# A change to a kernel

A Trainium2 kernel in Tile for eight cores. Each change is traced through the code before it is run; then its result is given, and at the end why.

## The inputs

From the reference program:

~~~python
D_MODEL = 2048
BATCH = 1
SEQ = 512
DEPTH = 1
BRANCH_W = D_MODEL // 2
HEAD_DIM = 128
N_HEADS_A = BRANCH_W // HEAD_DIM
DH_A = HEAD_DIM // 2
DV_A = HEAD_DIM
N_HEADS_B = BRANCH_W // HEAD_DIM
N_KV_B = N_HEADS_B // 4
GROUP_B = N_HEADS_B // N_KV_B
DH_B = HEAD_DIM
ROPE_THETA = 10000.0
GRID_W = 64
Q_BLOCK = 128
EPS = 1e-6
COL_SIZES = (
    N_HEADS_A * 2 * DH_A,
    N_HEADS_A * 2 * DH_A,
    N_HEADS_A * DV_A,
    BRANCH_W,
    N_HEADS_B * DH_B,
    N_KV_B * DH_B,
    N_KV_B * DH_B,
    BRANCH_W,
    D_MODEL,
    D_MODEL,
)
COL_TOTAL = int(sum(COL_SIZES))
SPLIT_POINTS = tuple(int(c) for c in np.cumsum(COL_SIZES)[:-1])
kernel_name = "hybrid_gated_diffattn_axialgqa_block"
_drawn_inputs = setup_float32
def setup_float32(seed: int = 0) -> dict:
    key = jax.random.key(0)
    ks = jax.random.split(key, 16)
    f32 = jnp.float32
    x = jax.random.normal(ks[0], (BATCH, SEQ, D_MODEL), f32)
    norm_g = 1.0 + 0.01 * jax.random.normal(ks[1], (DEPTH, D_MODEL), f32)
    w_in = jax.random.normal(ks[2], (DEPTH, D_MODEL, COL_TOTAL), f32) * D_MODEL ** -0.5
    lambda_q1 = 0.1 * jax.random.normal(ks[3], (DEPTH, DH_A), f32)
    lambda_k1 = 0.1 * jax.random.normal(ks[4], (DEPTH, DH_A), f32)
    lambda_q2 = 0.1 * jax.random.normal(ks[5], (DEPTH, DH_A), f32)
    lambda_k2 = 0.1 * jax.random.normal(ks[6], (DEPTH, DH_A), f32)
    subln_g = 1.0 + 0.01 * jax.random.normal(ks[7], (DEPTH, DV_A), f32)
    q_norm_g = 1.0 + 0.01 * jax.random.normal(ks[8], (DEPTH, DH_B), f32)
    k_norm_g = 1.0 + 0.01 * jax.random.normal(ks[9], (DEPTH, DH_B), f32)
    w_out_a = jax.random.normal(ks[10], (DEPTH, BRANCH_W, D_MODEL), f32) * BRANCH_W ** -0.5
    w_out_b = jax.random.normal(ks[11], (DEPTH, BRANCH_W, D_MODEL), f32) * BRANCH_W ** -0.5
    w_o = jax.random.normal(ks[12], (DEPTH, D_MODEL, D_MODEL), f32) * D_MODEL ** -0.5
    final_g = 1.0 + 0.01 * jax.random.normal(ks[13], (D_MODEL,), f32)
    return {"x": x, "norm_g": norm_g, "w_in": w_in,
            "lambda_q1": lambda_q1, "lambda_k1": lambda_k1,
            "lambda_q2": lambda_q2, "lambda_k2": lambda_k2,
            "subln_g": subln_g, "q_norm_g": q_norm_g, "k_norm_g": k_norm_g,
            "w_out_a": w_out_a, "w_out_b": w_out_b, "w_o": w_o, "final_g": final_g}
def setup_float32(seed=0):
    import zlib
    import numpy as np
    out = dict(_drawn_inputs(seed))
    spreads = {}
    factors = {'norm_g': 8.0,
     'lambda_q1': 8.0,
     'lambda_k1': 5.961,
     'lambda_q2': 8.0,
     'lambda_k2': 2.728,
     'subln_g': 8.0,
     'q_norm_g': 8.0,
     'k_norm_g': 8.0,
     'final_g': 5.551}
    for name, (base, spread) in spreads.items():
        noise = np.random.default_rng([zlib.crc32(name.encode()), seed]).standard_normal(out[name].shape)
        drawn = base * np.exp(spread * noise) if base else spread * noise
        out[name] = __import__('jax').numpy.asarray(drawn.astype(out[name].dtype))
    for name, factor in factors.items():
        out[name] = (out[name] * factor).astype(out[name].dtype)
    return out
def setup_inputs():
    return {k: jnp.asarray(v).astype(jnp.bfloat16) for k, v in setup_float32(0).items()}
~~~

## The kernel

This version passes the check below. Lines that stand in the diff are not repeated here, as marked.

~~~python
import numpy as np
from concourse import mybir
import concourse.bass as bass
from concourse.masks import make_identity
BF = mybir.dt.bfloat16
F16 = mybir.dt.float16
F32 = mybir.dt.float32
I32 = mybir.dt.int32
AF = mybir.ActivationFunctionType
OP = mybir.AluOpType
AX = mybir.AxisListType
EPS = 1e-6
GROUPS = [list(range(8))]
def input_shard_spec():
    return {}
def _tables():
    inv = 1.0 / (10000.0 ** (np.arange(0, 64, 2, dtype=np.float32) / np.float32(64)))
    s = np.arange(512, dtype=np.float32)
    angs = [s[:, None] * inv, np.floor(s / 64)[:, None] * inv, (s % 64)[:, None] * inv]
    cos = np.concatenate([np.concatenate([np.cos(a), np.cos(a)], 1) for a in angs], 1)
    sin = np.concatenate([np.concatenate([-np.sin(a), np.sin(a)], 1) for a in angs], 1)
    both = np.stack([cos, sin], 1).reshape(4, 128, 2, 192).transpose(1, 2, 0, 3)
    return np.ascontiguousarray(both.reshape(128, 2 * 4 * 192)).astype(np.float16)
def kernel(tc, ins, outs):
    nc = tc.nc
    x, w = ins["x"], ins["w_in"]
    tab = nc.inline_tensor(_tables(), name="ropetab")
    out = outs[0]
    pid_sp = nc.sync.partition_id()
    o128 = nc.sync.snap(pid_sp * 128)
    o64 = nc.sync.snap(pid_sp * 64)
    o256 = nc.sync.snap(pid_sp * 256)
    g2 = nc.vector.snap((nc.vector.partition_id() // 4) * 2)
# ... lines 34 to 39 stand in the diff
            if bufs:
                kw = dict(bufs=bufs, tag=tag or name)
            return sb.tile(shape, dt, name=name, **kw)
        def acc(name, tag="f"):
# ... lines 44 to 61 stand in the diff
            y = t([128, n], F32, tagp + "_y")
            q = t([128, n], F32, tagp + "_q")
            nc.vector.tensor_scalar(v[:], src, scale, EPS, op0=OP.mult, op1=OP.add)
            nc.vector.tensor_scalar(h[:], v[:], -0.5, None, op0=OP.mult)
            nc.vector.tensor_scalar(
                y[:].bitcast(I32), v[:].bitcast(I32), 1, None, op0=OP.logical_shift_right
            )
            nc.vector.tensor_scalar(
                y[:].bitcast(I32), y[:].bitcast(I32), -1.0, float(0x5F3759DF),
                op0=OP.mult, op1=OP.add,
            )
            for it in range(2):
                nc.vector.tensor_tensor(q[:], y[:], y[:], op=OP.mult)
                nc.vector.tensor_tensor(q[:], q[:], h[:], op=OP.mult)
                nc.vector.scalar_tensor_tensor(
                    dst if it == 1 else y[:], q[:], 1.5, y[:], op0=OP.add, op1=OP.mult
                )
        xt = t([128, 4, 2048], BF, "xt", bufs=1, tag="xm")
        gn16 = t([16, 128], BF, "gn16")
        w1 = t([128, 16, 4, 128], BF, "w1", bufs=1, tag="w1")
        wkv = t([128, 16, 64], BF, "wkv")
        wz = t([128, 16, 2, 128], BF, "wz", bufs=1, tag="wz")
        wg = t([128, 16, 2, 256], BF, "wg")
        woa = t([128, 8, 256], BF, "woa")
        wob = t([128, 8, 256], BF, "wob")
        wo = t([128, 16, 256], BF, "wo")
        rt = t([128, 2, 4, 192], F16, "rt", bufs=1, tag="rt")
        lam4 = t([128, 4, 64], BF, "lam4")
        gq = t([128, 128], BF, "gq")
        gk = t([128, 128], BF, "gk")
        gs = t([128, 128], BF, "gs")
        gf = t([128, 256], BF, "gf")
        xr = x[0].rearrange("(s p) d -> p s d", p=128)
        wr = w[0].rearrange("(k p) c -> p k c", p=128)
        def load_x(c):
            nc.sync.dma_start(
                out=xt[:, :, c * 256:(c + 1) * 256], in_=xr[:, :, c * 256:(c + 1) * 256]
            )
        def load_gate(j, base, kk, n):
            ks = slice(n * kk, n * kk + n)
            nc.sync.dma_start(out=wg[:, ks, j, :], in_=wr[:, ks, bass.ds(o256 + base, 256)])
        load_x(0)
        nc.scalar.dma_start(out=gn16[:], in_=ins["norm_g"][0].rearrange("(k p) -> k p", p=128))
        load_x(1)
        for c in range(8):
            ks = slice(2 * c, 2 * c + 2)
            if c > 1:
                load_x(c)
            if c % 2 == 0:
                load_gate(0, 6656, c // 2, 4)
            for j, base in enumerate((0, 1024, 4096, 2048)):
                nc.sync.dma_start(
                    out=w1[:, ks, j, :], in_=wr[:, ks, bass.ds(o128 + base, 128)]
                )
            if c % 2 == 0:
                ks = slice(2 * c, 2 * c + 4)
                nc.sync.dma_start(out=wkv[:, ks, :], in_=wr[:, ks, bass.ds(o64 + 5120, 64)])
            if c == 4:
                nc.sync.dma_start(out=rt[:], in_=tab[:, :].rearrange("p (a s c) -> p a s c", a=2, s=4))
                for tl, n in ((gq, "q_norm_g"), (gk, "k_norm_g"), (gs, "subln_g")):
                    nc.sync.dma_start(out=tl[:], in_=ins[n][0].partition_broadcast(128))
        for j, n in enumerate(("lambda_q1", "lambda_k1", "lambda_q2", "lambda_k2")):
            nc.sync.dma_start(out=lam4[:, j, :], in_=ins[n][0].partition_broadcast(128))
        for kk in range(4):
            for j, base in enumerate((3072, 5632)):
                ks = slice(4 * kk, 4 * kk + 4)
                nc.sync.dma_start(
                    out=wz[:, ks, j, :], in_=wr[:, ks, bass.ds(o128 + base, 128)]
                )
        for kk in range(4):
            load_gate(1, 8704, kk, 4)
        for tl, n in ((woa, "w_out_a"), (wob, "w_out_b")):
            nc.sync.dma_start(
                out=tl[:],
                in_=ins[n][0].rearrange("(k p) c -> p k c", p=128)[:, :, bass.ds(o256, 256)],
            )
        for kk in range(2):
            ks = slice(8 * kk, 8 * kk + 8)
            nc.sync.dma_start(
                out=wo[:, ks, :],
                in_=ins["w_o"][0].rearrange("(k p) c -> p k c", p=128)[:, ks, bass.ds(o256, 256)],
            )
        xres = t([128, 4, 256], BF, "xres", bufs=1, tag="rt")
        nc.sync.dma_start(out=xres[:], in_=xr[:, :, bass.ds(o256, 256)])
        nc.sync.dma_start(
            out=gf[:], in_=ins["final_g"][bass.ds(o256, 256)].partition_broadcast(128)
        )
        idb = t([128, 128], BF, "idb")
        idh = t([128, 128], F16, "idh")
        onesh = t([128, 128], F16, "onesh")
        epst = t([128, 1], F32, "epst")
# ... lines 153 to 178 stand in the diff
                    gpa[c][:], wg[:, k, 0, c * 128:(c + 1) * 128], xT[:, k, :],
                    start=(k == 0), stop=(k == 15),
                )
        def proj_kv(k, s):
            nc.tensor.matmul(
                kvp[:, s * 64:(s + 1) * 64], xT[:, k, s * 128:(s + 1) * 128], wkv[:, k, :],
                start=(k == 0 and s == 0), stop=(k == 15), skip_group_check=True,
            )
        def proj(k, s):
            nc.tensor.matmul(
                qkv[s][:], xT[:, k, s * 128:(s + 1) * 128], w1[:, k].rearrange("p a b -> p (a b)"),
                start=(k == 0), stop=(k == 15),
# ... lines 191 to 221 stand in the diff
        rsqrt(rstd[:], sst[:], 4, 1.0 / 2048, "rx")
        hrstd = t([128, 4], F32, "hrstd")
        nc.vector.tensor_scalar(hrstd[:], rstd[:], 0.5, None, op0=OP.mult)
# ... lines 225 to 235 stand in the diff
        nc.vector.reduce_sum(lsum[:], lprod[:], axis=AX.X)
        lexp = t([128, 2], F32, "lexp")
        nc.scalar.activation(lexp[:], lsum[:], AF.Exp)
        nlam = t([128, 1], F32, "nlam")
        nc.vector.scalar_tensor_tensor(
            nlam[:], lexp[:, 1:2], -0.2, lexp[:, 0:1], op0=OP.add, op1=OP.subtract
        )
        tabf = t([128, 2, 4, 384], F16, "tabf")
        tabk = t([128, 2, 4, 128], F16, "tabk")
        def swapped(ap):
            return ap.rearrange("p (b h f) -> p b h f", h=2, f=32)[:, :, ::-1, :]
        def blocks(ap):
            return ap.rearrange("p (b h f) -> p b h f", h=2, f=32)
        gsw = t([128, 2, 128], BF, "gsw")
        for j, g in enumerate((gq, gk)):
            nc.gpsimd.tensor_copy(blocks(gsw[:, j, :]), swapped(g[:]))
        for a in range(2):
            nc.gpsimd.tensor_copy(
                tabf[:, a, :, 0:256].rearrange("p s (b c) -> p s b c", b=4),
                rt[:, a, :, 0:64].unsqueeze(2).to_broadcast([128, 4, 4, 64]),
            )
            for j, dst, g in ((0, tabf[:, a, :, 256:384], gq), (1, tabk[:, a], gk)):
                gg = g[:] if a == 0 else gsw[:, j, :]
                nc.gpsimd.tensor_tensor(
# ... lines 260 to 270 stand in the diff
        mallt = t([128, 2, 8, 512], BF, "mallt", bufs=1, tag="xm")
        mall = [mallt[:, h] for h in range(2)]
        fallt = t([128, 4, 8, 258], BF, "fallt")
        def send(cc, j, dst, src):
            inc = cc.remote_dma_broadcast_einops(
# ... lines 276 to 317 stand in the diff
                    nc.tensor.matmul(
# ... lines 319 to 339 stand in the diff
                    nc.tensor.matmul(
# ... lines 341 to 434 stand in the diff
                jo = t([128, 128], BF, "jo", bufs=2)
                nc.scalar.activation(jo[:], oA[:, q * 128:(q + 1) * 128], AF.Square, accum_out=so[:, q:q + 1])
            ro = t([128, 4], F32, "ro")
            ri = t([128, 4], F32, "ri")
            sn = t([128, 4], F32, "sn")
            nc.vector.reciprocal(ri[:], denA[:, :, 0])
            nc.vector.tensor_tensor(sn[:], ri[:], ri[:], op=OP.mult)
            nc.vector.tensor_tensor(sn[:], sn[:], so[:], op=OP.mult)
            rsqrt(ro[:], sn[:], 4, 1.0 / 128, "ro")
            nc.vector.tensor_tensor(ro[:], ro[:], ri[:], op=OP.mult)
# ... lines 445 to 478 stand in the diff
                for b, (wt, oall) in enumerate(((woa, oallA), (wob, oallB))):
                    y = acc(f"y{h}{b}", "fs"[b])
                    for c in range(2):
                        for k in range(8):
                            nc.tensor.matmul(
                                y[:, c * 256:(c + 1) * 256], wt[:, k, c * 128:(c + 1) * 128],
                                oall[:, k, hs], start=(k == 0), stop=(k == 7),
                            )
                    m = t([128, 2, 256], BF, f"m{b}", bufs=2)
                    nc.vector.scalar_tensor_tensor(
                        m[:], thg[:, b, :, hs], 1.0, y[:].rearrange("p (c s) -> p c s", c=2),
                        op0=OP.add, op1=OP.mult,
                    )
                    ys.append(m)
                mT = t([128, 512], BF, "mT", bufs=2)
                nc.vector.tensor_tensor(
                    mT[:], ys[0][:].rearrange("p c s -> p (c s)"), ys[1][:].rearrange("p c s -> p (c s)"), op=OP.add
                )
                send(cc, 3 + h, mall[h], mT[:])
            ots = t([128, 2, 8, 256], BF, "ots", bufs=1, tag="wz")
            for s in range(4):
                h, sl = s // 2, s % 2
                yo = acc(f"yo{s}")
                for k in range(16):
                    lo = (k % 2) * 256 + sl * 128
                    nc.tensor.matmul(
                        yo[:, 0:256], mall[h][:, k // 2, lo:lo + 128],
                        wo[:, k, :], start=(k == 0), stop=(k == 15),
                    )
                fin = t([128, 258], BF, "fin", bufs=2)
                xn = t([128, 256], F32, "xn", bufs=2)
                nc.vector.scalar_tensor_tensor(
                    xn[:], yo[:, 0:256], 0.5, xres[:, s, :], op0=OP.mult, op1=OP.add
                )
                jf = t([128, 256], BF, "jf", bufs=2)
                fsq = t([128, 1], F32, "fsq", bufs=2)
                nc.scalar.activation(jf[:], xn[:], AF.Square, accum_out=fsq[:])
                nc.vector.tensor_tensor(fin[:, 0:256], xn[:], gf[:], op=OP.mult)
                nc.vector.tensor_copy(fin[:, 256:257], fsq[:])
                nc.vector.tensor_tensor(fin[:, 257:258], fsq[:], fin[:, 256:257], op=OP.subtract)
                fall = fallt[:, s]
                send(cc, 5 + s, fall, fin[:])
                fs = t([128, 1], F32, f"fs{s}")
                nc.vector.reduce_sum(fs[:], fall[:, :, 256:258], axis=AX.XY)
                fr = t([128, 1], F32, f"fr{s}")
                nc.scalar.activation(fr[:], fs[:], AF.Sqrt, bias=epst[:], scale=1.0 / 2048)
                nc.vector.reciprocal(fr[:], fr[:])
                ot = ots[:, s % 2]
                nc.vector.tensor_scalar(ot, fall[:, :, 0:256], fr[:], None, op0=OP.mult)
                nc.sync.dma_start(
                    out=out[0, s * 128:(s + 1) * 128, :], in_=ot.rearrange("p r c -> p (r c)")
                )
~~~

## The check

Each version is built for the chip and then run in the instruction-level simulator with its race detector on. The run must end, and the outputs must be finite and agree with the reference within bounds. A version can fail by a data race, a semaphore race, a deadlock, NaN or inf, wrong values, a read of memory that it has not written, or a refusal by the build. The simulator fills memory that was never written with NaN and refuses most reads of bytes that still belong to an earlier tile. Tile gives a tile its slot at its first write; tiles of one tag take their slots in the order in which the code first writes them, while other ready work may be reordered; a deadlock over slots is found when the kernel is built.

## Change 1, to the kernel above

~~~diff
--- before.py
+++ after.py
@@ -34,6 +34,7 @@
     with (
         tc.sbuf_pool(name="sb", bufs=1) as sb,
         tc.psum_pool(name="ps", bufs=1) as ps,
+        tc.manual_schedule(engines={mybir.EngineType.PE}),
     ):
         def t(shape, dt, name, bufs=None, tag=None):
             kw = {}
@@ -44,18 +45,10 @@
             return ps.tile([128, 512], F32, name=name, tag=tag, bufs=2)
         def po(name, shape=(128, 512)):
             return ps.tile(list(shape), F32, name=name, tag="o", bufs=2)
-        halves = []
         turn = [0]
-        def tp_bank(tag):
-            b = ps.tile([128, 2, 4, 128], BF, name="tpb_" + tag, tag=tag, bufs=1)
-            halves.extend([b[:, 0], b[:, 1]])
-        def tp(dt, name):
-            h = halves[turn[0] % len(halves)]
+        def bank(name):
             turn[0] += 1
-            return h if dt == BF else h.bitcast(dt)
-        tp_bank("tp")
-        def kv_bank(name):
-            return ps.tile([128, 512], F32, name=name, tag="kv", bufs=1)
+            return ps.tile([128, 512], F32, name=name, tag=("tp", "kv")[turn[0] % 2], bufs=1)
         def rsqrt(dst, src, n, scale, tagp):
             v = t([128, n], F32, tagp + "_v")
             h = t([128, n], F32, tagp + "_h")
@@ -153,26 +146,33 @@
         nc.vector.memset(epst[:], EPS)
         warm = t([128, 512], BF, "warm", bufs=1, tag="junk")
         nc.vector.memset(warm[:], 0.0)
-        wp = kv_bank("wp")
-        for i in range(9):
+        wp = bank("wp")
+        for i in range(8):
             nc.tensor.matmul(wp[:], warm[:, 0:128], warm[:], start=True, stop=True)
         make_identity(nc, idb[:])
         nc.vector.tensor_copy(idh[:], idb[:])
         nc.vector.memset(onesh[:], 1.0)
-        gT_ps = tp(BF, "gT_ps")
-        nc.tensor.transpose(gT_ps[:, 0, 0:16], gn16[:], idb[0:16, 0:16])
+        xpb = bank("xpb")[:].bitcast(BF).rearrange("p (h s c) -> p h s c", h=2, s=4)
+        nc.tensor.transpose(xpb[:, 1, 3, 0:16], gn16[:], idb[0:16, 0:16])
         gT = t([128, 16], F32, "gT")
-        nc.vector.tensor_copy(gT[:], gT_ps[:, 0, 0:16])
+        nc.vector.tensor_copy(gT[:], xpb[:, 1, 3, 0:16])
         xT = t([128, 16, 512], F16, "xT")
         qkv = [acc(f"qkv{s}", "sf"[s % 2]) for s in range(4)]
-        kvp = kv_bank("kvp")
+        kvp = bank("kvp")
         gpa = [po(f"gpa{c}") for c in range(2)]
+        junk = t([128, 512], BF, "junk", bufs=1, tag="junk")
+        ss = t([128, 4, 4], F32, "ss")
         def xpose(k):
-            p = tp(BF, f"xp{k}")
-            for s in range(4):
-                nc.tensor.transpose(p[:, s, :], xt[:, s, k * 128:(k + 1) * 128], idb[:])
-            src = p.rearrange("p a b -> p (a b)")
+            for s in range(4):
+                nc.tensor.transpose(xpb[:, k % 2, s, :], xt[:, s, k * 128:(k + 1) * 128], idb[:])
+            src = xpb[:, k % 2].rearrange("p a b -> p (a b)")
             nc.vector.tensor_scalar(xT[:, k, :], src, gT[:, k:k + 1], None, op0=OP.mult)
+            if k % 4 == 3:
+                for s in range(4):
+                    nc.scalar.activation(
+                        junk[:], xt[:, s, (k - 3) * 128:(k + 1) * 128], AF.Square,
+                        accum_out=ss[:, s, k // 4:k // 4 + 1],
+                    )
         def proj_gate(k):
             for c in range(2):
                 nc.tensor.matmul(
@@ -191,31 +191,18 @@
             )
         TAIL = 12
         xpose(0)
+        xpose(1)
+        done = 2
         for k in range(TAIL):
-            xpose(k + 1)
             proj_gate(k)
             for s in range(4):
                 proj(k, s)
             for s in range(4):
                 proj_kv(k, s)
-        for k in range(TAIL, 16):
-            if k < 15:
-                xpose(k + 1)
-            for s in range(4):
-                proj_kv(k, s)
-        for s in range(4):
-            for k in range(TAIL, 16):
-                proj(k, s)
-        for k in range(TAIL, 16):
-            proj_gate(k)
-        junk = t([128, 512], BF, "junk", bufs=1, tag="junk")
-        ss = t([128, 4, 4], F32, "ss")
-        for h in range(4):
-            for s in range(4):
-                nc.scalar.activation(
-                    junk[:], xt[:, s, h * 512:(h + 1) * 512], AF.Square,
-                    accum_out=ss[:, s, h:h + 1],
-                )
+            for _ in range(2 if k >= 8 else 1):
+                if done < 16:
+                    xpose(done)
+                    done += 1
         sst = t([128, 4], F32, "sst")
         nc.vector.reduce_sum(sst[:], ss[:], axis=AX.X)
         rstd = t([128, 4], F32, "rstd")
@@ -225,11 +212,6 @@
         dgr = t([128, 4, 128], F16, "dgr")
         for s in range(4):
             nc.vector.tensor_scalar(dgr[:, s, :], idh[:], rstd[:, s:s + 1], None, op0=OP.mult)
-        rbp = kv_bank("rbp")
-        for s in range(4):
-            nc.tensor.matmul(rbp[:, s * 128:(s + 1) * 128], onesh[:], dgr[:, s, :], start=True, stop=True)
-        rbc = t([128, 512], F32, "rbc")
-        nc.scalar.copy(rbc[:], rbp[:])
         lprod = t([128, 2, 64], F32, "lprod")
         nc.vector.tensor_tensor(lprod[:], lam4[:, 0::2, :], lam4[:, 1::2, :], op=OP.mult)
         lsum = t([128, 2], F32, "lsum")
@@ -260,11 +242,6 @@
                     dst, rt[:, a, :, 64:192], gg.unsqueeze(1).to_broadcast([128, 4, 128]), op=OP.mult
                 )
         kvm = t([128, 256], F16, "kvm")
-        nc.vector.tensor_tensor(
-            kvm[:].rearrange("p (s c) -> p s c", s=4),
-            kvp[:, 0:256].rearrange("p (s c) -> p s c", s=4),
-            rstd[:].unsqueeze(2).to_broadcast([128, 4, 64]), op=OP.mult,
-        )
         kvall = t([128, 8, 256], F16, "kvall")
         oallA = t([128, 8, 512], BF, "oallA")
         oallB = t([128, 8, 512], BF, "oallB")
@@ -276,42 +253,52 @@
                 dst, src, remote_sem=cc.sems[j], repeat="R p f -> S p R f"
             )
             cc.wait_inc(cc.sems[j], inc, acquire=[dst])
-        tp_bank("kv")
         X = t([128, 4, 512], F16, "X")
         R = t([128, 4, 384], F16, "R")
         qTA = t([128, 512], F16, "qTA")
         kTA = t([128, 512], F16, "kTA")
         qTB = t([128, 512], F16, "qTB")
-        ssq = t([128, 4], F32, "ssq")
+        kTB = t([128, 512], F16, "kTB")
+        ssqk = t([128, 8], F32, "ssqk")
+        rqk = t([128, 8], F32, "rqk")
         scq = t([128, 4], F32, "scq")
         ZA = t([128, 4, 128], BF, "ZA")
         ZB = t([128, 4, 128], BF, "ZB")
         thg = t([128, 2, 2, 512], BF, "thg")
-        def rope():
-            for s in range(4):
-                nc.scalar.activation(X[:, s, :], qkv[s][:], AF.Copy, scale=rstd[:, s:s + 1])
-                t1 = t([128, 384], F16, "t1", bufs=2)
-                t2 = t([128, 384], F16, "t2", bufs=2)
-                nc.vector.tensor_tensor(t1[:], X[:, s, 0:384], tabf[:, 0, s, :], op=OP.mult)
-                nc.vector.tensor_tensor(
-                    blocks(t2[:]), swapped(X[:, s, 0:384]), blocks(tabf[:, 1, s, :]), op=OP.mult
-                )
-                nc.vector.tensor_tensor(R[:, s, :], t1[:], t2[:], op=OP.add)
-            for j, dst in ((1, kTA), (0, qTA), (2, qTB)):
-                p = tp(F16, f"rT{j}")
-                for s in range(4):
-                    nc.tensor.transpose(p[:, s, :], R[:, s, j * 128:(j + 1) * 128], idh[:])
-                nc.scalar.activation(
-                    dst[:], p.rearrange("p a b -> p (a b)"), AF.Copy,
-                    scale=0.125 if j == 0 else 1.0,
-                )
-        def qnorm():
-            for s in range(4):
-                jq = t([128, 128], F16, "jq", bufs=2)
-                nc.scalar.activation(jq[:], X[:, s, 256:384], AF.Square, accum_out=ssq[:, s:s + 1])
-            rsqrt(scq[:], ssq[:], 4, 1.0 / 128, "rq")
-            nc.vector.tensor_scalar(scq[:], scq[:], 128.0 ** -0.5, None, op0=OP.mult)
-        def zgates():
+        rbc = t([128, 512], F16, "rbc")
+        ga16 = t([128, 2, 512], F16, "ga16")
+        def rope(s):
+            nc.scalar.activation(X[:, s, :], qkv[s][:], AF.Copy, scale=rstd[:, s:s + 1])
+            t1 = t([128, 384], F16, "t1", bufs=2)
+            t2 = t([128, 384], F16, "t2", bufs=2)
+            nc.vector.tensor_tensor(t1[:], X[:, s, 0:384], tabf[:, 0, s, :], op=OP.mult)
+            nc.vector.tensor_tensor(
+                blocks(t2[:]), swapped(X[:, s, 0:384]), blocks(tabf[:, 1, s, :]), op=OP.mult
+            )
+            nc.vector.tensor_tensor(R[:, s, :], t1[:], t2[:], op=OP.add)
+        def halves(b, dt=F16):
+            return b[:].bitcast(dt).rearrange("p (h s c) -> p h s c", h=2, s=4)
+        def rope_T(s):
+            for j in range(3):
+                nc.tensor.transpose(rT[j][:, s, :], R[:, s, j * 128:(j + 1) * 128], idh[:])
+        def flat(ap):
+            return ap.rearrange("p a b -> p (a b)")
+        def z_post(s, zp):
+            th_z = t([128, 256], F32, "th_z", bufs=2)
+            nc.scalar.activation(th_z[:], zp[:, 0:256], AF.Tanh, scale=hrstd[:, s:s + 1])
+            zs = t([128, 256], F32, "zs", bufs=2)
+            nc.vector.scalar_tensor_tensor(
+                zs[:], th_z[:], 1.0, zp[:, 0:256], op0=OP.add, op1=OP.mult
+            )
+            nc.gpsimd.tensor_scalar(ZB[:, s, :], zs[:, 128:256], hrstd[:, s:s + 1], None, op0=OP.mult)
+            za = t([128, 128], F32, "za", bufs=2)
+            nc.gpsimd.tensor_scalar(za[:], zs[:, 0:128], hrstd[:, s:s + 1], 0.8, op0=OP.mult, op1=OP.mult)
+            nc.gpsimd.tensor_tensor(ZA[:, s, :], za[:], gs[:], op=OP.mult)
+        def gate_act(b, c, src):
+            gt = t([128, 512], F32, "gt", bufs=2)
+            nc.vector.tensor_tensor(gt[:], src, rbc[:], op=OP.mult)
+            nc.scalar.activation(thg[:, b, c, :], gt[:], AF.Tanh, scale=0.5)
+        def filler():
             for s in range(4):
                 zp = acc(f"zp{s}")
                 for k in range(16):
@@ -319,21 +306,9 @@
                         zp[:, 0:256], xT[:, k, s * 128:(s + 1) * 128],
                         wz[:, k].rearrange("p a b -> p (a b)"), start=(k == 0), stop=(k == 15),
                     )
-                th_z = t([128, 256], F32, "th_z", bufs=2)
-                nc.scalar.activation(th_z[:], zp[:, 0:256], AF.Tanh, scale=hrstd[:, s:s + 1])
-                zs = t([128, 256], F32, "zs", bufs=2)
-                nc.vector.scalar_tensor_tensor(
-                    zs[:], th_z[:], 1.0, zp[:, 0:256], op0=OP.add, op1=OP.mult
-                )
-                nc.gpsimd.tensor_scalar(ZB[:, s, :], zs[:, 128:256], hrstd[:, s:s + 1], None, op0=OP.mult)
-                za = t([128, 128], F32, "za", bufs=2)
-                nc.gpsimd.tensor_scalar(za[:], zs[:, 0:128], hrstd[:, s:s + 1], 0.8, op0=OP.mult, op1=OP.mult)
-                nc.gpsimd.tensor_tensor(ZA[:, s, :], za[:], gs[:], op=OP.mult)
-        def gate_act(b, c, gp):
-            gt = t([128, 512], F32, "gt", bufs=2)
-            nc.vector.tensor_tensor(gt[:], gp[:], rbc[:], op=OP.mult)
-            nc.scalar.activation(thg[:, b, c, :], gt[:], AF.Tanh, scale=0.5)
-        def mgates_b():
+                    if k == 15:
+                        z_post(s, zp)
+                    yield 1
             for c in range(2):
                 gp = acc(f"gp{c}")
                 for k in range(16):
@@ -341,94 +316,104 @@
                         gp[:], wg[:, k, 1, c * 128:(c + 1) * 128], xT[:, k, :],
                         start=(k == 0), stop=(k == 15),
                     )
-                gate_act(1, c, gp)
-        def attn_pv(PT, P, o, q, V, evac):
-            pt = tp(BF, "pt")
+                    if k == 15:
+                        gate_act(1, c, gp[:])
+                    yield 2
+        fillit = filler()
+        def fill(n):
+            while n > 0:
+                step = next(fillit, None)
+                if step is None:
+                    return
+                n -= step
+        denA = t([128, 4, 2], F32, "denA")
+        denB = t([128, 4], F32, "denB")
+        kr = t([128, 4, 128], F16, "kr")
+        vB = t([128, 4, 128], F16, "vB")
+        kn = t([128, 4, 128], F16, "kn")
+        def a_scores(q):
+            st = {}
+            for h in range(2):
+                P = t([128, 512], BF, f"P{h}", bufs=2)
+                sp = acc(f"sA{q}{h}", "s")
+                nc.tensor.matmul(
+                    sp[:], qTA[64 * h:64 * h + 64, q * 128:(q + 1) * 128],
+                    kTA[64 * h:64 * h + 64, :], start=True, stop=True,
+                )
+                nb = t([128, 1], F32, "nb", bufs=4)
+                nc.vector.reduce_max(nb[:], sp[:], axis=AX.X, negate=True)
+                nc.scalar.activation(P[:], sp[:], AF.Exp, bias=nb[:], accum_out=denA[:, q, h:h + 1])
+                st[h] = P
+            rc = t([128, 1], F32, "rc", bufs=2)
+            cf = t([128, 1], F32, "cf", bufs=2)
+            nc.vector.reciprocal(rc[:], denA[:, q, 1:2])
+            nc.vector.scalar_tensor_tensor(
+                cf[:], rc[:], nlam[:], denA[:, q, 0:1], op0=OP.mult, op1=OP.mult
+            )
+            dg = t([128, 128], BF, "dg", bufs=2)
+            nc.vector.tensor_scalar(dg[:], idb[:], cf[:], None, op0=OP.mult)
+            return st[0], st[1], dg
+        def a_T(q, st):
+            P1, P2, dg = st
+            pt = bank(f"ptA{q}")
             for kb in range(4):
-                nc.tensor.transpose(pt[:, kb, :], P[:, kb * 128:(kb + 1) * 128], idb[:])
-            evac(PT[:], pt.rearrange("p a b -> p (a b)"))
+                ks = slice(kb * 128, (kb + 1) * 128)
+                nc.tensor.matmul(pt[:, ks], P1[:, ks], idb[:], start=True, stop=False)
+                nc.tensor.matmul(pt[:, ks], P2[:, ks], dg[:], start=False, stop=True)
+            PT = t([128, 512], BF, "PT", bufs=2)
+            nc.scalar.copy(PT[:], pt[:])
+            return PT
+        def pv(o, q, PT, V):
             for kb in range(4):
                 nc.tensor.matmul(
-                    o[:, q * 128:(q + 1) * 128], PT[:, kb, :], V(kb),
+                    o[:, q * 128:(q + 1) * 128], PT[:, kb * 128:(kb + 1) * 128], V(kb),
                     start=(kb == 0), stop=(kb == 3),
                 )
-        denA = t([128, 4, 2], F32, "denA")
-        def attn_a():
-            oA = po("oA")
-            for q in range(4):
-                P1 = t([128, 512], BF, "P1", bufs=2)
-                P2 = t([128, 512], BF, "P2", bufs=2)
-                for h, P in ((0, P1), (1, P2)):
-                    sp = acc(f"sA{q}{h}", "s")
-                    nc.tensor.matmul(
-                        sp[:], qTA[64 * h:64 * h + 64, q * 128:(q + 1) * 128],
-                        kTA[64 * h:64 * h + 64, :], start=True, stop=True,
-                    )
-                    nb = t([128, 1], F32, "nb", bufs=4)
-                    nc.vector.reduce_max(nb[:], sp[:], axis=AX.X, negate=True)
-                    nc.scalar.activation(P[:], sp[:], AF.Exp, bias=nb[:], accum_out=denA[:, q, h:h + 1])
-                rc = t([128, 1], F32, "rc", bufs=2)
-                cf = t([128, 1], F32, "cf", bufs=2)
-                nc.vector.reciprocal(rc[:], denA[:, q, 1:2])
-                nc.vector.scalar_tensor_tensor(
-                    cf[:], rc[:], nlam[:], denA[:, q, 0:1], op0=OP.mult, op1=OP.mult
-                )
-                Pd = t([128, 512], BF, "Pd", bufs=2)
-                nc.vector.scalar_tensor_tensor(
-                    Pd[:], P2[:], cf[:], P1[:], op0=OP.mult, op1=OP.add
-                )
-                PT = t([128, 4, 128], BF, "PT", bufs=2)
-                attn_pv(PT, Pd, oA, q, lambda kb: X[:, kb, 384:512], nc.scalar.copy)
-            return oA
-        def attn_b_kv():
-            kr = t([128, 4, 128], F16, "kr")
-            vB = t([128, 4, 128], F16, "vB")
+        def b_kv():
             for dst, base in ((kr, 0), (vB, 4)):
                 nc.vector.tensor_copy(
                     dst[:].rearrange("p s (i c) -> p i s c", i=2),
                     kvall[:, bass.ds(g2 + base, 2), :].rearrange("p i (s c) -> p i s c", s=4),
                 )
-            ssk = t([128, 4], F32, "ssk")
             for s in range(4):
                 jk = t([128, 128], F16, "jk", bufs=2)
-                nc.scalar.activation(jk[:], kr[:, s, :], AF.Square, accum_out=ssk[:, s:s + 1])
-            rk = t([128, 4], F32, "rk")
-            rsqrt(rk[:], ssk[:], 4, 1.0 / 128, "rk")
+                nc.scalar.activation(jk[:], kr[:, s, :], AF.Square, accum_out=ssqk[:, 4 + s:5 + s])
             k1 = t([128, 512], F16, "k1")
             k2 = t([128, 512], F16, "k2")
-            krf = kr[:].rearrange("p s c -> p (s c)")
-            nc.vector.tensor_tensor(k1[:], krf, tabk[:, 0].rearrange("p s c -> p (s c)"), op=OP.mult)
-            nc.vector.tensor_tensor(
-                blocks(k2[:]), swapped(krf), blocks(tabk[:, 1].rearrange("p s c -> p (s c)")), op=OP.mult
-            )
-            nc.vector.tensor_tensor(k1[:], k1[:], k2[:], op=OP.add)
-            pk = tp(F16, "pk")
-            kn = t([128, 4, 128], F16, "kn")
-            for s in range(4):
-                nc.vector.tensor_scalar(kn[:, s, :], k1[:, s * 128:(s + 1) * 128], rk[:, s:s + 1], None, op0=OP.mult)
+            krf = flat(kr[:])
+            nc.gpsimd.tensor_tensor(k1[:], krf, flat(tabk[:, 0]), op=OP.mult)
+            nc.gpsimd.tensor_tensor(blocks(k2[:]), swapped(krf), blocks(flat(tabk[:, 1])), op=OP.mult)
+            nc.gpsimd.tensor_tensor(k1[:], k1[:], k2[:], op=OP.add)
+            rsqrt(rqk[:], ssqk[:], 8, 1.0 / 128, "rqk")
+            nc.vector.tensor_scalar(scq[:], rqk[:, 0:4], 128.0 ** -0.5, None, op0=OP.mult)
+            for s in range(4):
+                nc.vector.tensor_scalar(
+                    kn[:, s, :], k1[:, s * 128:(s + 1) * 128], rqk[:, 4 + s:5 + s], None, op0=OP.mult
+                )
+        def b_kT():
+            pk = halves(bank("pk"))[:, 0]
+            for s in range(4):
                 nc.tensor.transpose(pk[:, s, :], kn[:, s, :], idh[:])
-            kTB = t([128, 512], F16, "kTB")
-            nc.scalar.copy(kTB[:], pk.rearrange("p a b -> p (a b)"))
-            return kTB, vB
-        def attn_b(kTB, vB):
-            oB = po("oB")
-            denB = t([128, 4], F32, "denB")
-            for q in range(4):
-                sp = acc(f"sB{q}", "s")
-                nc.tensor.matmul(sp[:], qTB[:, q * 128:(q + 1) * 128], kTB[:], start=True, stop=True)
-                PB = t([128, 512], BF, "PB", bufs=2)
-                mx = t([128, 1], F32, "mx", bufs=2)
-                nb = t([128, 1], F32, "nbB", bufs=2)
-                nc.vector.reduce_max(mx[:], sp[:], axis=AX.X, negate=True)
-                nc.vector.tensor_scalar(nb[:], mx[:], scq[:, q:q + 1], None, op0=OP.mult)
-                nc.scalar.activation(
-                    PB[:], sp[:], AF.Exp, bias=nb[:], scale=scq[:, q:q + 1], accum_out=denB[:, q:q + 1]
-                )
-                PT = t([128, 4, 128], BF, "PT", bufs=2)
-                attn_pv(PT, PB, oB, q, lambda kb: vB[:, kb, :], nc.vector.tensor_copy)
-            rdB = t([128, 4], F32, "rdB")
-            nc.vector.reciprocal(rdB[:], denB[:])
-            return oB, rdB
+            nc.scalar.copy(kTB[:], flat(pk))
+        def b_scores(q):
+            sp = acc(f"sB{q}", "s")
+            nc.tensor.matmul(sp[:], qTB[:, q * 128:(q + 1) * 128], kTB[:], start=True, stop=True)
+            PB = t([128, 512], BF, "P0", bufs=2)
+            mx = t([128, 1], F32, "mx", bufs=2)
+            nb = t([128, 1], F32, "nbB", bufs=2)
+            nc.vector.reduce_max(mx[:], sp[:], axis=AX.X, negate=True)
+            nc.vector.tensor_scalar(nb[:], mx[:], scq[:, q:q + 1], None, op0=OP.mult)
+            nc.scalar.activation(
+                PB[:], sp[:], AF.Exp, bias=nb[:], scale=scq[:, q:q + 1], accum_out=denB[:, q:q + 1]
+            )
+            return PB
+        def b_T(q, PB):
+            pt = halves(bank(f"ptB{q}"), BF)[:, 0]
+            for kb in range(4):
+                nc.tensor.transpose(pt[:, kb, :], PB[:, kb * 128:(kb + 1) * 128], idb[:])
+            PT = t([128, 512], BF, "PT", bufs=2)
+            nc.vector.tensor_copy(PT[:], flat(pt))
+            return PT
         def subln(oA):
             so = t([128, 4], F32, "so")
             for q in range(4):
@@ -445,34 +430,101 @@
             return ro
         def gate_o(o, sc, Z, nm):
             og = t([128, 4, 128], BF, "og" + nm)
-            p = tp(BF, "oT" + nm)
             for q in range(4):
                 nc.vector.scalar_tensor_tensor(
                     og[:, q, :], o[:, q * 128:(q + 1) * 128], sc[:, q:q + 1], Z[:, q, :],
                     op0=OP.mult, op1=OP.mult,
                 )
+            return og
+        def gate_T(og, nm):
+            p = halves(bank("oT" + nm), BF)[:, 0]
+            for q in range(4):
                 nc.tensor.transpose(p[:, q, :], og[:, q, :], idb[:])
             oT = t([128, 512], BF, "oTs" + nm)
-            nc.vector.tensor_copy(oT[:], p.rearrange("p a b -> p (a b)"))
+            nc.vector.tensor_copy(oT[:], flat(p))
             return oT
         with tc.collective(
-            replica_groups=GROUPS, shared_outs=[kvall[:], oallA[:], oallB[:], mallt[:], fallt[:]], sems=9
+            replica_groups=GROUPS,
+            shared_outs=[kvall[:], oallA[:], oallB[:], mallt[:], fallt[:]], sems=9,
         ) as cc:
+            for k in range(TAIL, 16):
+                for s in range(4):
+                    proj_kv(k, s)
+            nc.vector.tensor_tensor(
+                kvm[:].rearrange("p (s c) -> p s c", s=4),
+                kvp[:, 0:256].rearrange("p (s c) -> p s c", s=4),
+                rstd[:].unsqueeze(2).to_broadcast([128, 4, 64]), op=OP.mult,
+            )
             send(cc, 0, kvall[:], kvm[:])
-            rope()
+            for s in range(4):
+                for k in range(TAIL, 16):
+                    proj(k, s)
+                rope(s)
+                if s == 1:
+                    rb_a, rb_b = halves(bank("rTa")), halves(bank("rTb"))
+                    rT = [rb_a[:, 0], rb_a[:, 1], rb_b[:, 0]]
+                if s >= 2:
+                    rope_T(s - 2)
+            proj_gate(12)
+            rope_T(2)
+            proj_gate(13)
+            proj_gate(14)
+            rope_T(3)
+            nc.scalar.copy(kTA[:], flat(rT[1]))
+            nc.vector.tensor_scalar(qTA[:], flat(rT[0]), 0.125, None, op0=OP.mult)
+            proj_gate(15)
+            fill(4)
             for c in range(2):
-                gate_act(0, c, gpa[c])
-            oA = attn_a()
+                nc.scalar.copy(ga16[:, c, :], gpa[c][:])
+            sA = a_scores(0)
+            nc.scalar.copy(qTB[:], flat(rT[2]))
+            rbp = bank("rbp")
+            for s in range(4):
+                nc.tensor.matmul(rbp[:, s * 128:(s + 1) * 128], onesh[:], dgr[:, s, :], start=True, stop=True)
+            nc.scalar.copy(rbc[:], rbp[:])
+            oA = po("oA")
+            oB = po("oB")
+            vA = lambda kb: X[:, kb, 384:512]
+            vBf = lambda kb: vB[:, kb, :]
+            fill(8)
+            for q in range(4):
+                cur = sA
+                if q < 3:
+                    sA = a_scores(q + 1)
+                    fill(1)
+                else:
+                    b_kT()
+                    sB = b_scores(0)
+                PT = a_T(q, cur)
+                if q == 0:
+                    for s in range(4):
+                        jq = t([128, 128], F16, "jq", bufs=2)
+                        nc.scalar.activation(jq[:], X[:, s, 256:384], AF.Square, accum_out=ssqk[:, s:s + 1])
+                if q == 1:
+                    b_kv()
+                fill(5)
+                pv(oA, q, PT, vA)
             ro = subln(oA)
-            kTB, vB = attn_b_kv()
-            qnorm()
-            oB, rdB = attn_b(kTB, vB)
-            zgates()
-            oTA = gate_o(oA, ro, ZA, "A")
+            for q in range(4):
+                cur = sB
+                if q < 3:
+                    sB = b_scores(q + 1)
+                PT = b_T(q, cur)
+                fill(4)
+                pv(oB, q, PT, vBf)
+                if q == 1:
+                    ogA = gate_o(oA, ro, ZA, "A")
+            oTA = gate_T(ogA, "A")
             send(cc, 1, oallA[:], oTA[:])
-            oTB = gate_o(oB, rdB, ZB, "B")
+            rdB = t([128, 4], F32, "rdB")
+            nc.vector.reciprocal(rdB[:], denB[:])
+            ogB = gate_o(oB, rdB, ZB, "B")
+            fill(10)
+            oTB = gate_T(ogB, "B")
             send(cc, 2, oallB[:], oTB[:])
-            mgates_b()
+            for c in range(2):
+                gate_act(0, c, ga16[:, c, :])
+            fill(1000)
             for h in range(2):
                 hs = slice(h * 256, (h + 1) * 256)
                 ys = []
~~~

### Trace

1. The diff in order:
   - `tc.manual_schedule(engines={mybir.EngineType.PE})` puts PE in written order.
   - `tp_bank`/`tp`/`kv_bank` become `bank`, alternating tags "tp" and "kv", one bank each.
   - Warm-up drops to 8 matmuls; `xpb` holds the x transposes in two halves; the squares move into `xpose`.
   - The projection tail (k 12 to 15) moves inside the collective, and so does the `kvm` product.
   - `rope` is split; `rT` lies over two banks. `ssq` becomes `ssqk`/`rqk`; `rbc` is F16; `ga16` is new.
   - `zgates` and `mgates_b` become the generator `filler`, advanced by `fill(n)`.
   - Attention A uses `dg` and an accumulating matmul in `a_T`; PB takes tag "P0".
   - The main sequence interleaves `fill`, scores, transposes, `pv` and `gate_o`.

2. PSUM tags: "s" 2, "f" 2, "o" 2, "tp" 1, "kv" 1, so 8 banks, all that PSUM has. `turn` rises before use: wp 1 kv, xpb 2 tp, kvp 3 kv, rTa 4 tp, rTb 5 kv, rbp 6 tp, ptA0 7 kv, ptA1 8 tp, ptA2 9 kv, pk 10 tp, ptA3 11 kv, ptB0..3 12 to 15, oTA 16 tp, oTB 17 kv.

3. Can written PE order deadlock on those slots? rTa needs xpb finished, whose last reader is the `xT` product of k=15. rTb needs kvp read by the `kvm` product, printed before it. rbp needs `kTA` and `qTA`, which read `rT[1]` and `rT[0]`, both in `rb_a`. ptA0 needs the `qTB` copy of `rT[2]`. pk needs `nc.scalar.copy(PT[:], pt[:])` of q=1, and `a_T(1)` precedes it. Each release depends only on earlier PE work. No cycle there.

4. Tags "s", "f", "o". qkv0 and qkv2 sit in "s", qkv1 and qkv3 in "f"; `rope(s)` evacuates each by its `X` copy. `fill(4)` first writes zp0 after rope(1), and `a_scores(0)` takes "s" after rope(0) and rope(2). oA and oB replace gpa0 and gpa1 once the `ga16` copies have read them; the first `pv` comes after. Closed.

5. Projection: does `xpose` stay ahead? `done` begins at 2; trips k=0..7 add one each, giving 10; k=8, 9, 10 add two each, giving 16. Trip k reads `xT[:, k]`, always written earlier. The bank shared by the two `xpb` halves sees PE writes and VectorE reads, a collision by the Trainium skill's PSUM page if they overlap in one quadrant. Both go through one tile, whose same-bank accesses by different engines Tile serializes.

6. `a_T`: `start=True, stop=False` on P1 with `idb`, then `start=False` on P2 with `dg`, per kb into columns `ks`. The Trainium skill's PSUM page says a `first_mm` clears written bits over the whole bank but not data. Each kb group closes before the next starts, so the earlier columns keep their sums. `dg = idb*cf` scales P2 by row, and P1ᵀ + P2ᵀ·diag(cf) equals the old `Pd` transposed. Sound.

7. "P0" has 2 buffers: at q=3 the live ones are P0 of `a_scores(3)` and PB of `b_scores(0)`; P0 of q=2 was consumed by `a_T(2)`. `b_scores(1)` then waits for `a_T(3)`, already written earlier on PE. Fits. `dg` likewise has at most two live.

8. `b_kv` at q=1 reads `ssqk[:, 0:8]` through `rsqrt(rqk...)`. Columns 0:4 are written at q=0 by the `jq` loop, 4:8 inside `b_kv`. Written before read. The GpSimd operands `k1`, `k2`, `krf`, `tabk` are all SBUF, so legal. SBUF growth is small: `ga16` adds 2 KiB while `Pd` and the old PB tag go.

9. `filler` now decides when ZA and ZB are written. `zgates()` used to stand whole before `gate_o(oA, ro, ZA, "A")`. Now `if k == 15: z_post(s, zp)` runs at generator steps 16, 32, 48 and 64, and only `z_post` writes `ZA[:, s, :]` and `ZB[:, s, :]`. Each of these 64 steps yields 1. Has step 64 been reached when the first reader is issued?

10. Running `fill` by hand: `fill(4)` after `proj_gate(15)` gives 4; `fill(8)` before the q loop gives 12. Loop A: q=0 runs `fill(1)` and `fill(5)`, 18; q=1, 24; q=2, 30; q=3 takes the else branch, which has no `fill(1)`, then `fill(5)`, 35. Loop B: q=0 `fill(4)`, 39; q=1 `fill(4)`, 43. Then `if q == 1: ogA = gate_o(oA, ro, ZA, "A")`.

11. At 43 steps, z_post(0) and z_post(1) have been issued; z_post(2) needs 48, z_post(3) needs 64. `gate_o` loops `for q in range(4)` and reads `Z[:, q, :]`, so `ZA[:, 2, :]` and `ZA[:, 3, :]` are read with no earlier write in the code. Does reordering rescue it? Dependencies follow code order: the read precedes the write, so the later `z_post(2)` write becomes the one that must wait. ZA is `t([128, 4, 128], BF, "ZA")` with no shared tag, so no earlier contents supply those 512 bytes per partition.

12. ZB repeats it: after loop B the count is 51, so `gate_o(oB, rdB, ZB, "B")` finds rows 0 to 2 written and `ZB[:, 3, :]` not. `fill(10)` comes after that call and reaches only 61. `z_post(3)` comes in `fill(1000)`.

13. `gate_act(0, c, ga16[:, c, :])` reads `rbc`, written well before from rbp, and writes `thg[:, 0]`; `fill(1000)` writes `thg[:, 1]` before the h loop reads `thg[:, b]`. That part holds.

14. Weighing: slot order, accumulation and the new operands close. The ZA read is certain on every schedule, because it is a matter of code order, and comes before the ZB one. The product in `ogA` takes unwritten bytes, which the simulator holds as NaN; the NaN is only the consequence. The forecast is a failure as a read of never-written memory, with a report of NaN the nearest alternative.

Verdict before the run: it reads memory that it has not written, or goes out of bounds (chance of passing: 4 in 100).

### Result

The version read memory that it had not written, or went out of bounds.

~~~text
concourse.bass_interp.WorkerFailure: Worker process crashed during simulation: 1 (exit code 1), 2 (exit code 1), 3 (exit code 1), 4 (exit code 1), 5 (exit code 1), 6 (exit code 1), 7 (exit code 1), 8 (exit code 1)
Worker 1 raised RuntimeError: Attempt to read data for sbuf tensor ZA_507 (id: 61) accessed memory that's uninitialized
(The other workers' errors are in this exception's `raised`, and on stderr.)
~~~

## Trying a fix

Step 11 found it: the message's `ZA_507` is `ZA`, whose rows 2 and 3 `gate_o` reads at step count 43. The filler must reach 64 first. 21 steps there close `ZA` and the `ZB` slip of step 12, while `ogA` stays inside the loop.

~~~diff
--- before.py
+++ after.py
@@ -514,4 +514,5 @@
                 pv(oB, q, PT, vBf)
                 if q == 1:
+                    fill(21)
                     ogA = gate_o(oA, ro, ZA, "A")
             oTA = gate_T(ogA, "A")
~~~

The count becomes 43 + 21 = 64, so all four `z_post` calls precede both `gate_o` calls. Later fills reach the `gp0` steps, which read only loaded weights and `xT`; its `gate_act` still falls in `fill(1000)`, after `rbc`. No tile is added, and the "f" slots free through earlier products. The remaining risk is a second fault that the crash hid, such as wrong values or a race in the new attention order; none shows in the code. Chance of passing: 86 in 100.

The patched version passed the check.

The pass confirms that the read of unwritten memory is gone and that no further fault stood behind it in the simulator; the patched version was not run on a chip. The patch cures the fault. In written PE order the 21 steps stand in one run between `pv` of q=1 and `b_scores(3)`, so later gaps get `gp0` steps instead of z steps. Larger counts in loop A could supply the same steps.

## Why change 1 failed

The rule is that bytes must be written before they are read; it comes from the check and the message. Dependencies follow code order, so a read does not wait for a write that the code issues later. Before the change the whole `zgates()` call stood ahead of the first `gate_o`. A chip would be harmed too: by the code, rows 2 and 3 of `ogA` would be formed from whatever SBUF held, and `oTA` is then sent to all cores (not run).

The trace in hindsight. The forecast was right. Steps 9 to 11 decided it, and their count recomputes. Step 12's 51 and 61 also recompute; the patched version lacks that `ZB` fault, since step 64 precedes both `gate_o` calls. Steps 3 and 4 on slots are borne out by the pass, since the patch keeps the bank order.

To carry over. When a block that filled a buffer whole becomes a generator advanced by counted calls, add up the steps issued before each reader and compare them with the step that makes the last write to the bytes which that reader takes.
